# A change to a kernel

A Trainium2 kernel in raw Bass. Each change is traced through the code before it is run; then its result is given, and at the end why.

## The inputs

From the reference program:

~~~python
D_MODEL = 1024
BATCH = 1
SEQ = 2048
DEPTH = 1
CHUNK = 64
ROPE_THETA = 10000.0
EPS = 1e-6
NEG_INF = -1e30
ATT_HEAD_DIM = 64
ATT_WIDTH = D_MODEL // 2
ATT_HEADS = ATT_WIDTH // ATT_HEAD_DIM
ATT_KV_HEADS = ATT_HEADS // 4
ATT_GROUP = ATT_HEADS // ATT_KV_HEADS
KV_WIDTH = ATT_KV_HEADS * ATT_HEAD_DIM
WINDOW = 128
WINDOW_CHUNKS = WINDOW // CHUNK
WIN_KEYS = WINDOW_CHUNKS * CHUNK
HGRN_WIDTH = D_MODEL - ATT_WIDTH
HGRN_EXPAND = 128
HGRN_HEADS = HGRN_WIDTH // HGRN_EXPAND
HGRN_HEAD_K = HGRN_EXPAND
HGRN_HEAD_V = HGRN_WIDTH // HGRN_HEADS
D_MIX = ATT_WIDTH + HGRN_WIDTH
_IN_SIZES = (ATT_WIDTH, KV_WIDTH, KV_WIDTH, ATT_WIDTH,
             HGRN_WIDTH, HGRN_WIDTH, HGRN_WIDTH, HGRN_WIDTH)
P_IN = int(sum(_IN_SIZES))
SPLIT_POINTS = tuple(int(v) for v in np.cumsum(_IN_SIZES)[:-1])
kernel_name = "hybrid_swa_sink_hgrn2_block"
_drawn_inputs = setup_inputs
def setup_inputs(seed: int = 0) -> dict:
    key = jax.random.key(seed)
    ks = jax.random.split(key, 8)
    x = jax.random.normal(ks[0], (BATCH, SEQ, D_MODEL), jnp.float32)
    w_norm_pre = 1.0 + 0.01 * jax.random.normal(ks[1], (DEPTH, D_MODEL), jnp.float32)
    w_in = jax.random.normal(ks[2], (DEPTH, D_MODEL, P_IN), jnp.float32) * D_MODEL ** -0.5
    attn_sinks = 0.5 * jax.random.normal(ks[3], (DEPTH, ATT_HEADS), jnp.float32)
    hgrn_lb = 0.1 * jax.random.normal(ks[4], (DEPTH + 1, HGRN_WIDTH), jnp.float32)
    hgrn_norm = 1.0 + 0.01 * jax.random.normal(ks[5], (DEPTH, HGRN_HEAD_V), jnp.float32)
    w_out = jax.random.normal(ks[6], (DEPTH, D_MIX, D_MODEL), jnp.float32) * D_MIX ** -0.5
    w_norm_post = 1.0 + 0.01 * jax.random.normal(ks[7], (DEPTH, D_MODEL), jnp.float32)
    return {"x": x, "w_norm_pre": w_norm_pre, "w_in": w_in, "attn_sinks": attn_sinks,
            "hgrn_lb": hgrn_lb, "hgrn_norm": hgrn_norm, "w_out": w_out,
            "w_norm_post": w_norm_post}
def setup_inputs(seed=0):
    import zlib
    import numpy as np
    out = dict(_drawn_inputs(seed))
    spreads = {}
    factors = {'w_norm_pre': 3.397, 'attn_sinks': 64.0, 'hgrn_norm': 37.797, 'w_norm_post': 46.243}
    for name, (base, spread) in spreads.items():
        noise = np.random.default_rng([zlib.crc32(name.encode()), seed]).standard_normal(out[name].shape)
        drawn = base * np.exp(spread * noise) if base else spread * noise
        out[name] = __import__('jax').numpy.asarray(drawn.astype(out[name].dtype))
    for name, factor in factors.items():
        out[name] = (out[name] * factor).astype(out[name].dtype)
    return out
~~~

## The kernel

This version passes the check below. Parts that the changes do not touch are left out, as marked.

~~~python
import math
from contextlib import ExitStack
import numpy as np
import concourse.bass as bass
from concourse import mybir
FP32 = mybir.dt.float32
FP32R = mybir.dt.float32r
INT32 = mybir.dt.int32
ALU = mybir.AluOpType
ACT = mybir.ActivationFunctionType
AX = mybir.AxisListType
P = 128
SEQ, D_MODEL = 2048, 1024
N = 512
TILES = SEQ // N
KT = D_MODEL // P
CHUNK = 64
CHUNKS = N // CHUNK
PAIRS = N // P
HEADS = 4
QT = 4
EPS = 1e-6
NEG_INF = -1e30
SCALE = 0.125
ROPE_THETA = 10000.0
K_TILE, V_TILE = 0, 1
# ... lines 27 to 29 left out
WT = OUT0 + KT
ROPE_TILES = [K_TILE] + [Q0 + j for j in range(QT)]
RAW_SLOTS = 4
SPLIT_SLOT = [s for r in (4, 4, 4, 4, 4, 4, 4, 3, 3) for s in range(r)]
SPLIT_SLOT = SPLIT_SLOT * (TILES - 1) + [w % 4 for w in range(WT)]
assert len(SPLIT_SLOT) == TILES * WT and OUT0 == 26
SCORES0 = Z0 + 2
PAIR0 = H0 + 3
XSQ = [s for s in range(PAIR0 + 3, OUT0) if (s - 1 - H0) % 4 != 0][:KT]
MIXA = {SCORES0 + CHUNKS + 3: (0, 1), SCORES0 + CHUNKS + 4: (2, 3)}
H_PARTS = {OUT0 + 1: (0, 1, 2), OUT0 + 2: (3, 4, 5), OUT0 + 3: (6, 7)}
XSUM = 2
V_TURN = 4
LAST = [(b, k) for ks in (range(KT - 2), range(KT - 2, KT)) for b in (0, 1) for k in ks] + [(b, k) for b in (2, 3) for k in range(KT)]
def forget(h):
    return H0 + 4 * h
def query(h):
    return H0 + 4 * h + 1
def value(h):
    return H0 + 4 * h + 2
def gate(h):
    return H0 + 4 * h + 3
def before(i):
    return next((j for j in range(i - 1, -1, -1) if SPLIT_SLOT[j] == SPLIT_SLOT[i]), None)
def split_at(s):
    return [w for w in (s + 2, s + 3) if w - s == (2 if w % WT in (0, 1, 2, 31, 32, 33) else 3)]
def splits(t, s):
    return [t * WT + w for w in split_at(s) if 2 < t * WT + w < FRESH]
LATE = 6
FRESH = WT + LATE
DVE_LOW = range(3, FRESH)
FIRST_SPLIT = 2
ENTRY = [(w, k - lag, part) for first, last in ((0, 4), (4, 6), (6, 8)) for w in (K_TILE, V_TILE)
         for k in range(first, last + 1) for lag, part in ((0, 0), (1, 1), (1, 2)) if first <= k - lag < last]
Y_POOL = (0, 2)
class Count:
    def __init__(self, sem, per_tile):
        self.sem, self.per_tile = sem, per_tile
    def start(self, engine):
        engine.sem_inc(self.sem, self.per_tile)
    def after(self, tile, i):
        assert -self.per_tile <= i < self.per_tile
        return tile * self.per_tile + (self.per_tile + i + 1)
def hybrid_block(nc, x, x_rows, weights, cos, sin, vectors, w_post, squares, out, kept):
    ctx = ExitStack()
    with ctx:
        def sb(name, shape, dt=FP32):
            return ctx.enter_context(nc.sbuf_tensor(name, [P] + shape, dt))
        def sem(name):
            return ctx.enter_context(nc.semaphore(name))
# ... lines 80 to 93 left out
        q_mid, k_mid = sb("q_mid", [N]), sb("k_mid", [N])
        v_r, z_r, h_mix = sb("v_r", [N]), sb("z_r", [N]), sb("h_mix", [N])
# ... lines 96 to 98 left out
        kv_tok = sb("kv_tok", [2, N])
# ... lines 100 to 104 left out
        ones_r = sb("ones_r", [P], FP32R)
        ones = ones_r[:, :].bitcast(FP32)
        sq_in = sb("sq_in", [2, P])
        ident = sq_in[:, 0, :]
# ... lines 109 to 122 left out
        o_sq, o_scale = v_r, v_r
        o_sq_hi, o_sq_lo = mix_hi[:, KT - 1, :], mix_lo[:, KT - 1, :]
# ... lines 125 to 128 left out
        bank = [ctx.enter_context(nc.psum_tensor(f"bank{i}", [P, N], FP32)) for i in range(4)]
        head_b = bank[3]
        score_b, turn_b = (ctx.enter_context(nc.psum_tensor(n, [P, 2, N], FP32)) for n in ("score_b", "turn_b"))
        sum_b, att_o, value_b = turn_b[:, 0, :], turn_b[:, 0, :], turn_b[:, 1, :]
        def acc(w):
            return bank[w % 3]
# ... lines 135 to 141 left out
        stored = [sem(f"stored{i}") for i in range(2)]
        def count(name, per_tile):
            return Count(sem(name), per_tile)
        tile_done = count("tile_done", WT - 2)
        x_summed, y_done, values_turned = count("x_summed", 1), count("y_done", 8), count("values_turned", 1)
        scored, turned, weighed = (count(n, PAIRS) for n in ("scored", "turned", "weighed"))
        k_turned, v_turned, a_done, u_done = (count(n, HEADS) for n in ("k_turned", "v_turned", "a_done", "u_done"))
        o_done, o_summed = count("o_done", HEADS), count("o_summed", HEADS)
        hi_split, swapped = count("hi_split", WT), count("swapped", len(ROPE_TILES))
        gate_ln, gate_sig = (count(n, QT + HEADS) for n in ("gate_ln", "gate_sig"))
        f_ln, f_sig, f_log, f_exp = (count(n, HEADS) for n in ("f_ln", "f_sig", "f_log", "f_exp"))
        p_exp, p_turned, v_win_ready = count("p_exp", PAIRS), count("p_turned", PAIRS), count("v_win_ready", 1)
        k_ready, v_ready, o_squared, o_rstd = (count(n, HEADS) for n in ("k_ready", "v_ready", "o_squared", "o_rstd"))
        mixa_hi, mixh_hi = count("mixa_hi", QT), count("mixh_hi", HEADS)
        x_squared, h_hi_done = count("x_squared", KT), count("h_hi_done", KT)
        y_squared, x_rstd, y_rstd = count("y_squared", 8), count("x_rstd", 1), count("y_rstd", 4)
        act_step = count("act_step", 2 * (QT + HEADS) + 2 * HEADS + HEADS + 1 + 4)
        tile_read = count("tile_read", OUT0)
        roped = count("roped", len(ROPE_TILES))
        gate_arg = count("gate_arg", QT + HEADS)
        f_gate, f_scan = count("f_gate", HEADS), count("f_scan", HEADS)
        a_masked, state_done, o_gated, head_mixed = (count(n, HEADS) for n in ("a_masked", "state_done", "o_gated", "head_mixed"))
        m_sub, p_inv, gated = (count(n, PAIRS) for n in ("m_sub", "p_inv", "gated"))
# ... lines 165 to 171 left out
        lo_split = count("lo_split", WT)
# ... lines 173 to 178 left out
        def loaded(sems, uses, tile, i, n=1):
            return (sems, tile * (16 * n * uses) + 16 * n * (i + 1))
        def wait_raw(engine, i):
            engine.wait_ge(w_loaded[i % RAW_SLOTS], 16 * (i // RAW_SLOTS + 1))
        def uses(slot, start, end):
            return SPLIT_SLOT[start:end].count(slot)
        def wait_saved(engine, i):
            slot = SPLIT_SLOT[i]
            engine.wait_ge(w_saved[slot], 32 * uses(slot, LATE, min(i, FRESH)))
        def wait_slot(engine, i):
            if before(i) is None:
                return
            tile, v = divmod(before(i), WT)
            if v in (OUT0 + 3, WT - 1):
                engine.wait_ge(y_done.sem, y_done.after(tile, 3 if v == OUT0 + 3 else 7))
            else:
                engine.wait_ge(tile_done.sem, tile_done.after(tile, v - (v > OUT0 + 3)))
        def wait_split(engine, tile, w):
            slot, i = SPLIT_SLOT[tile * WT + w], tile * WT + w
            if i < FRESH:
                engine.wait_ge(lo_split.sem, lo_split.after(tile, w))
            else:
                engine.wait_ge(w_ready[slot], 32 * uses(slot, FRESH, i + 1))
        def chunk(c, n=1):
            return slice(c * CHUNK, (c + n) * CHUNK)
        def by_pair(ap):
            return ap.rearrange("p (q n) -> p q n", q=PAIRS)
        def pair(p):
            return slice(p * P, (p + 1) * P)
        block = ctx.enter_context(nc.Block())
        @block.sync
        def _(sp):
            def load_x(tile, k):
                if k == 0:
                    sp.wait_ge(h_lo_done.sem, h_lo_done.after(tile - 1, -1))
                    sp.wait_ge(x_squared.sem, x_squared.after(tile - 1, -1))
                    sp.wait_ge(finished.sem, finished.after(tile - 2, -1))
                    sp.wait_ge(finished_pool.sem, finished_pool.after(tile - 2, -1))
                sp.dma_start(x_in[:, k:k + 2, :],
                             x[bass.ts(tile, P), k * N:(k + 2) * N].rearrange("p (k n) -> p k n", n=N)).then_inc(x_quarter[k // 2], 16)
            def load_raw(i):
                if i >= RAW_SLOTS:
                    sp.wait_ge(lo_split.sem, lo_split.after(0, 0) + i - RAW_SLOTS)
                w, slot = i % WT, i % RAW_SLOTS
                sp.dma_start(w_raw[:, slot, :, :],
                             weights[w * P:(w + 1) * P, :].rearrange("p (k m) -> p k m", k=KT)).then_inc(w_loaded[slot], 16)
            def save_split(i):
                w, slot = i % WT, SPLIT_SLOT[i]
                sp.wait_ge(lo_split.sem, lo_split.after(0, 0) + i)
                for part, rows in ((w_hi, kept[0]), (w_lo, kept[1])):
                    sp.dma_start(rows[w * P:(w + 1) * P, :].rearrange("p (k m) -> p k m", k=KT),
                                 part[:, slot, :, :].bitcast(FP32)).then_inc(w_saved[slot], 16)
            def load_split(tile, w):
                slot = SPLIT_SLOT[tile * WT + w]
                wait_slot(sp, tile * WT + w)
                wait_saved(sp, tile * WT + w)
                for part, rows in ((w_hi, kept[0]), (w_lo, kept[1])):
                    sp.dma_start(part[:, slot, :, :].bitcast(FP32),
                                 rows[w * P:(w + 1) * P, :].rearrange("p (k m) -> p k m", k=KT)).then_inc(w_ready[slot], 16)
            def load_tables(t):
                sp.wait_ge(roped.sem, roped.after(t - 1, -1))
                sp.dma_start(cos_t[:, :], cos[bass.ts(t, P), :]).then_inc(tables_loaded, 16)
                sp.dma_start(sin_t[:, :], sin[bass.ts(t, P), :]).then_inc(tables_loaded, 16)
            def load_residual(t, half):
                k = half * KT // 2
                if t + 1 < TILES:
                    sp.wait_ge(h_lo_done.sem, h_lo_done.after(t + 1, k + KT // 2 - 1))
                else:
                    sp.wait_ge(h_lo_done.sem, h_lo_done.after(t, -1))
                    sp.wait_ge(x_squared.sem, x_squared.after(t, -1))
                    sp.wait_ge(finished.sem, finished.after(t - 1, -1))
                    sp.wait_ge(finished_pool.sem, finished_pool.after(t - 1, -1))
                sp.dma_start(x_in[:, k:k + KT // 2, :].rearrange("p (b h) n -> p b (h n)", h=2),
                             x_rows[bass.ds(t * N + half * 2 * P, 2 * P), :].rearrange("(b p) f -> p b f", p=P)).then_inc(res_loaded, 16)
            sp.dma_start(vec[:, :], vectors).then_inc(vec_loaded, 16)
            sp.dma_start(x_in[:, 0, :], x[0:P, 0:N]).then_inc(x_head, 16)
# ... lines 255 to 284 left out
                sp.dma_start(out[bass.ds((TILES - 1) * N + b * P, P), cols[0] * N:(cols[-1] + 1) * N].rearrange("p (h n) -> p h n", n=N),
                              q_gate[:, 2 * b + cols[0]:2 * b + cols[-1] + 1, :]).then_inc(stored[b // 2], 16)
            sp.wait_ge(stored[0], 32 * (TILES + 1))
            sp.wait_ge(stored[1], 48 * TILES + 32)
        @block.tensor
        def _(pe):
            for c in (tile_done, x_summed, y_done, values_turned, scored, turned, weighed, k_turned, v_turned, a_done, u_done, o_done, o_summed):
                c.start(pe)
            def sum_x(tile):
                pe.wait_ge(y_read.sem, y_read.after(tile, -4))
                pe.wait_ge(x_added.sem, x_added.after(tile, KT - 2))
                pe.matmul(sum_b, ones, x_acc[:, :], start=True, stop=True).then_inc(x_summed.sem, 1)
            def products(t, w, m, last):
                k, part = m // 3, m % 3
                s = SPLIT_SLOT[t * WT + w]
                stationary, moving = ((w_hi, h_hi), (w_lo, h_hi), (w_hi, h_lo))[part]
                mm = pe.matmul(acc(w)[:, :], stationary[:, s, k, :], moving[:, k, :],
                               start=(m == 0), stop=(m == 3 * KT - 1), skip_group_check=True)
                if last:
                    mm.then_inc(tile_done.sem, 1)
            def out_product(t, half, k, b, part):
                w = OUT0 + 4 * half + k // 2
                mix, weight = ((mix_hi, w_hi), (mix_lo, w_hi), (mix_hi, w_lo))[part]
                mm = pe.matmul(y_bank[half][b][:, :], mix[:, k, b * P:(b + 1) * P],
                               weight[:, SPLIT_SLOT[t * WT + w], (k % 2) * 4:(k % 2) * 4 + 4, :].rearrange("p a m -> p (a m)"),
                               start=(k == 0 and part == 0), stop=(k == KT - 1 and part == 2), skip_group_check=True)
                if k == KT - 1 and part == 2:
                    mm.then_inc(y_done.sem, 1)
                return mm
            def scores(t, q):
                if q == 0:
                    pe.wait_ge(roped.sem, roped.after(t, QT))
                    pe.wait_ge(y_read.sem, y_read.after(t, -1))
                else:
                    pe.wait_ge(m_sub.sem, m_sub.after(t, q - 1))
                for odd in range(2):
                    for hp in range(2):
                        for g in range(2):
                            half = slice(64 * g, 64 * g + 64)
                            mm = pe.matmul(score_b[:, g, pair(2 * odd + hp)],
                                           queries[half, hp, 2 * q + odd, :, :].rearrange("p j n -> p (j n)"),
                                           k_slots[half, q:q + PAIRS + odd + 1:PAIRS + odd, :], start=True, stop=True)
                mm.then_inc(scored.sem, 1)
            def turn(t, q):
                pe.wait_ge(gated.sem, gated.after(t, q - 1))
                pe.wait_ge(p_normed.sem, p_normed.after(t, q))
                for b in range(8):
                    for j in range(2):
                        half = slice(64 * j, 64 * j + 64)
                        mm = pe.transpose(turn_b[:, j, chunk(b)], probs[half, b, :], ident[half, half])
                mm.then_inc(turned.sem, 1)
            def weigh(t, q):
                pe.wait_ge(p_turned.sem, p_turned.after(t, q))
                if q == 0:
                    pe.wait_ge(v_win_ready.sem, v_win_ready.after(t, 0))
                for odd in range(2):
                    for g in range(2):
                        i = 4 * g + 2 * odd
                        mm = pe.matmul(att_o[64 * g:64 * g + 64, 2 * P * odd:2 * P * (odd + 1)], v_win[:, 2 * q + odd, 64 * g:64 * g + 64],
                                       probs_t[:, i:i + 2, :].rearrange("p h n -> p (h n)"), start=True, stop=True)
                mm.then_inc(weighed.sem, 1)
            def turn_values(t):
                pe.wait_ge(tile_read.sem, tile_read.after(t, V_TILE))
                pe.wait_ge(y_read.sem, y_read.after(t, -2))
                for p in range(PAIRS):
                    mm = pe.transpose(value_b[:, pair(p)], v_t[:, pair(p)], ident)
                mm.then_inc(values_turned.sem, 1)
            def turn_keys(t, h):
                pe.wait_ge(k_mid_done.sem, k_mid_done.after(t, h))
                pe.wait_ge(o_rstd.sem, o_rstd.after(t, h - 1))
                for p in range(PAIRS):
                    mm = pe.transpose(head_b[:, pair(p)], k_mid[:, pair(p)], ident)
                mm.then_inc(k_turned.sem, 1)
            def turn_inputs(t, h):
                pe.wait_ge(k_ready.sem, k_ready.after(t, h))
                pe.wait_ge(tile_read.sem, tile_read.after(t, value(h)))
                for p in range(PAIRS):
                    mm = pe.transpose(head_b[:, pair(p)], v_r[:, pair(p)], ident)
                mm.then_inc(v_turned.sem, 1)
            def head_scores(t, h):
                pe.wait_ge(v_ready.sem, v_ready.after(t, h))
                for p in range(PAIRS):
                    mm = pe.matmul(head_b[:, pair(p)], k_mid[:, pair(p)], q_mid[:, pair(p)], start=True, stop=True)
                mm.then_inc(a_done.sem, 1)
            def head_states(t, h):
                pe.wait_ge(a_masked.sem, a_masked.after(t, h))
                for p in range(PAIRS):
                    mm = pe.matmul(head_b[:, pair(p)], kv_tok[:, 0, pair(p)], kv_tok[:, 1, pair(p)], start=True, stop=True)
                mm.then_inc(u_done.sem, 1)
            def head_out(t, h):
                pe.wait_ge(state_done.sem, state_done.after(t, h))
                for p in range(PAIRS):
                    pe.matmul(head_b[:, pair(p)], kv_tok[:, 1, pair(p)], a_t[:, pair(p)],
                              start=True, stop=False, skip_group_check=True)
                    mm = pe.matmul(head_b[:, pair(p)], read_state[:, p, :], q_mid[:, pair(p)],
                                   start=False, stop=True, skip_group_check=True)
                mm.then_inc(o_done.sem, 1)
            def head_sum(t, h):
                pe.wait_ge(o_low.sem, o_low.after(t, h))
                pe.wait_ge(o_gated.sem, o_gated.after(t, h))
                pe.matmul(head_b[:, :], ones_r[:, :], o_sq_hi, start=True, stop=False, skip_group_check=True)
                pe.matmul(head_b[:, :], ones_r[:, :], o_sq_lo, start=False, stop=True,
                          skip_group_check=True).then_inc(o_summed.sem, 1)
            def between(t, w, m):
                q, odd = divmod(w - SCORES0, 2)
                if w == XSUM and m == (0 if t else 8):
                    pe.wait_ge(stored[1], 32)
                    sum_x(t)
                if w == V_TURN and m == 12:
                    turn_values(t)
                if m == 4 and not odd:
                    if 0 <= q < PAIRS:
                        scores(t, q)
                    if 1 <= q <= PAIRS:
                        turn(t, q - 1)
                for h in range(HEADS):
                    if w == gate(h) and m == 4:
                        turn_keys(t, h)
                    if w == gate(h) and m == 10:
                        turn_inputs(t, h)
                    if w == gate(h) and m == 17:
                        head_scores(t, h)
                    if w == gate(h) + 1 and m == 8:
                        head_states(t, h)
                    if w == gate(h) + 2 and m == 12:
                        head_out(t, h)
                    if w == gate(h) + 3 and m == 20:
                        head_sum(t, h)
                if m == 17 and not odd and 1 <= q <= PAIRS:
                    weigh(t, q - 1)
            pe.wait_ge(dve_setup, 1)
            for i in range(8):
                pe.matmul(head_b[:, 0:P], ones, ones, start=True, stop=True)
            for t in range(TILES):
                if t == 0:
                    for w, k, part in ENTRY:
                        if k == 0 and part == 0:
                            pe.wait_ge(y_read.sem, y_read.after(0, (2, 3)[w] - 8))
                            pe.wait_ge(hi_split.sem, hi_split.after(0, w))
                        if k == 0 and part == 1:
                            wait_split(pe, 0, w)
# ... lines 426 to 430 left out
                for w in range(0 if t else V_TILE + 1, OUT0):
# ... lines 432 to 434 left out
                    else:
                        pe.wait_ge(tile_read.sem, tile_read.after(t, w - 3))
                    for m in range(3 * KT):
                        if w == 0 and m % 3 == 0:
                            pe.wait_ge(h_lo_done.sem, h_lo_done.after(t, m // 3))
                        between(t, w, m)
                        products(t, w, m, m == 3 * KT - 1)
                pe.wait_ge(mixa_lo.sem, mixa_lo.after(t, QT - 1))
                order = [(2 * w + i, b) for w in range(3) for b in range(4) for i in range(2)] + [(KT - 2, b) for b in range(4)]
                step = 3 * (KT - 1)
                for i, (k, b) in enumerate(order):
                    for part in range(3):
                        between(t, OUT0 + (3 * i + part) // step, (3 * i + part) % step)
                        if part == 0 and i % 8 == 0:
                            wait_split(pe, t, OUT0 + i // 8)
                        if part == 0 and k == 0 and b:
                            pe.wait_ge(tile_read.sem, tile_read.after(t, OUT0 - 4 + b))
                        if part == 0 and i % 8 == 0 and k == KT - 2:
                            pe.wait_ge(mixh_lo.sem, mixh_lo.after(t, HEADS - 2))
                        mm = out_product(t, 0, k, b, part)
                    if i % 8 == 7:
                        mm.then_inc(tile_done.sem, 1)
                pe.wait_ge(mixh_lo.sem, mixh_lo.after(t, HEADS - 1))
                for b in range(4):
                    for part in range(3):
                        mm = out_product(t, 0, KT - 1, b, part)
                if t + 1 < TILES:
                    for w in range(4):
# ... lines 463 to 467 left out
                        if w < 3:
                            mm.then_inc(tile_done.sem, 1)
                else:
                    for b, k in LAST:
                        if b == 0 and k % 2 == 0:
                            wait_split(pe, t, OUT0 + 4 + k // 2)
                        for part in range(3):
                            out_product(t, 1, k, b, part)
        @block.scalar
        def _(act):
            for c in (hi_split, swapped, gate_ln, gate_sig, f_ln, f_sig, f_log, f_exp, p_exp, p_turned, v_win_ready, k_ready, v_ready,
                      o_squared, o_rstd, mixa_hi, mixh_hi, x_squared, h_hi_done, y_squared, x_rstd, y_rstd, act_step):
                c.start(act)
            act.preload_act_table_set("natural_log_exp_and_others")
            for i in range(2):
                act.dma_start(sq_in[:, i, :], squares[:, i * P:(i + 1) * P]).then_inc(stored[1], 16)
            links = [0]
            def then(tile, instruction):
                instruction.then_inc(act_step.sem, 1)
                act.wait_ge(act_step.sem, act_step.after(tile, links[0]))
                links[0] += 1
            def split_hi(i):
                wait_slot(act, i)
                wait_saved(act, i)
                wait_raw(act, i)
                act.activation(w_hi[:, SPLIT_SLOT[i], :, :], w_raw[:, i % RAW_SLOTS, :, :], ACT.Copy).then_inc(hi_split.sem, 1)
            def log1p_exp(tile, src, dst):
                then(tile, act.activation(dst, src, ACT.Abs))
                then(tile, act.activation(dst, dst, ACT.Exp, scale=-1.0))
                return act.activation(dst, dst, ACT.Ln, bias=1.0)
            def gate_first(t, i):
                act.wait_ge(tile_read.sem, tile_read.after(t, Z0 + i if i < QT else gate(i - QT)))
                act.wait_ge(gate_done.sem, gate_done.after(t, i - 1))
                log1p_exp(t, g_b[:, :], g_a[:, :]).then_inc(gate_ln.sem, 1)
            def gate_second(t, i):
                act.wait_ge(gate_arg.sem, gate_arg.after(t, i))
                act.activation(g_a[:, :], g_a[:, :], ACT.Exp).then_inc(gate_sig.sem, 1)
            def exp_scores(t, q):
                act.wait_ge(m_sub.sem, m_sub.after(t, q))
                act.activation(sink_d[:, :], sink_d[:, :], ACT.Exp, scale=SCALE)
                act.activation(probs[:, :, :], probs[:, :, :], ACT.Exp, scale=SCALE).then_inc(p_exp.sem, 1)
            def rstd(tile, src, dst, width, bias=eps[:, :]):
                then(tile, act.activation(dst, src, ACT.Ln, scale=1.0 / width, bias=bias))
                return act.activation(dst, dst, ACT.Exp, scale=-0.5)
            def square_x(tile, k):
                act.wait_ge(x_quarter[k // 2], 16 * (tile + 1))
                if k:
                    act.wait_ge(x_added.sem, x_added.after(tile, k - 2))
                dst = x_acc if k == 0 else x_sq
                act.activation(dst[:, :], x_in[:, k, :], ACT.Square).then_inc(x_squared.sem, 1)
            def round_h(tile, k):
                act.activation(h_hi[:, k, :], x_in[:, k, :], ACT.Copy, scale=w_pre[:, k:k + 1]).then_inc(h_hi_done.sem, 1)
            def square_y(t, half, b):
                i = 4 * half + b
                act.wait_ge(y_done.sem, y_done.after(t, i))
                act.wait_ge(y_squared.sem, y_squared.after(t, i - 1))
                act.activation(f_c[:, :], y_bank[half][b][:, :], ACT.Square, accum_out=y_sq[:, i:i + 1]).then_inc(y_squared.sem, 1)
# ... lines 525 to 540 left out
            for t in range(TILES):
                links[0] = 0
                for s in range(WT):
# ... lines 544 to 546 left out
                    if s == XSUM:
                        act.wait_ge(x_summed.sem, x_summed.after(t, 0))
                        rstd(t, sum_b, x_scale[:, :], D_MODEL).then_inc(x_rstd.sem, 1)
                    for k in H_PARTS.get(s, ()) if t + 1 < TILES else ():
                        round_h(t + 1, k)
# ... lines 552 to 554 left out
                    if s - 1 in ROPE_TILES:
                        r = ROPE_TILES.index(s - 1)
                        dst = (f_b, f_d)[r % 2]
                        act.wait_ge(tile_done.sem, tile_done.after(t, s - 1))
                        act.wait_ge(roped.sem, roped.after(t, r - 2))
                        act.wait_ge(k_mid_done.sem, k_mid_done.after(t, -1))
                        for b in range(4):
                            copy = act.activation(dst[32 * b:32 * b + 32, :], acc(s - 1)[32 * (b ^ 1):32 * (b ^ 1) + 32, :], ACT.Copy)
                        copy.then_inc(swapped.sem, 1)
                    if z is not None:
                        gate_first(t, z)
                    if kind == 0:
                        act.wait_ge(tile_read.sem, tile_read.after(t, forget(h)))
                        log1p_exp(t, f_b[:, :], f_a[:, :]).then_inc(f_ln.sem, 1)
                    if kind == 1:
                        act.wait_ge(f_scan.sem, f_scan.after(t, h))
                        act.activation(f_b[:, :], f_c[:, :], ACT.Exp, scale=-1.0)
                        act.activation(to_mid[:, h % 2, :], g_mid[:, :], ACT.Exp)
                        act.activation(to_end[:, h % 2, :], by_pair(f_c[:, :])[:, :, P - 1], ACT.Exp)
                        act.activation(f_d[:, :], f_c[:, :], ACT.Exp).then_inc(f_exp.sem, 1)
                    if kind == 3:
                        gate_first(t, QT + h)
                    for head in range(HEADS):
                        if s == gate(head):
                            act.wait_ge(k_turned.sem, k_turned.after(t, head))
                            act.activation(kv_tok[:, 0, :], head_b[:, :], ACT.Copy).then_inc(k_ready.sem, 1)
                    if not odd and 1 <= q <= PAIRS:
                        act.wait_ge(turned.sem, turned.after(t, q - 1))
                        act.activation(probs_t[:, :, :].rearrange("p b (j n) -> p j b n", j=2),
                                       turn_b[:, :, :].rearrange("p j (b n) -> p j b n", b=8), ACT.Copy).then_inc(p_turned.sem, 1)
                    for head in range(HEADS):
                        if s == gate(head):
                            act.wait_ge(v_turned.sem, v_turned.after(t, head))
                            act.activation(kv_tok[:, 1, :], head_b[:, :], ACT.Copy).then_inc(v_ready.sem, 1)
                    if z is not None:
                        gate_second(t, z)
                    if kind == 0:
                        act.wait_ge(f_arg.sem, f_arg.after(t, h))
                        act.activation(f_a[:, :], f_a[:, :], ACT.Exp).then_inc(f_sig.sem, 1)
                    if kind == 3:
                        gate_second(t, QT + h)
                    for head in range(HEADS):
                        if s == gate(head) + 4:
                            act.wait_ge(head_mixed.sem, head_mixed.after(t, head))
                            act.activation(mix_hi[:, QT + head, :], h_mix[:, :], ACT.Copy).then_inc(mixh_hi.sem, 1)
                    for i in splits(t, s) if s != K_TILE + 1 else ():
                        split_hi(i)
                    if not odd and 0 <= q < PAIRS:
                        exp_scores(t, q)
                    if kind == 0:
                        act.wait_ge(f_gate.sem, f_gate.after(t, h))
                        act.activation(f_b[:, :], f_b[:, :], ACT.Ln).then_inc(f_log.sem, 1)
                    for head in range(HEADS):
                        if s == gate(head) + 2:
                            act.wait_ge(o_done.sem, o_done.after(t, head))
                            act.activation(o_sq_hi, head_b[:, :], ACT.Square)
                            act.activation(o_sq[:, :], head_b[:, :], ACT.Square).then_inc(o_squared.sem, 1)
                        if s == gate(head) + 3:
                            act.wait_ge(o_summed.sem, o_summed.after(t, head))
                            rstd(t, head_b[:, :], o_scale[:, :], P).then_inc(o_rstd.sem, 1)
                    if s == V_TURN + 1:
                        turned_v = by_pair(value_b)
                        act.wait_ge(values_turned.sem, values_turned.after(t, 0))
                        act.activation(v_win[0:64, 0::2, :], turned_v[0:64, :, :], ACT.Copy)
                        act.activation(v_win[64:128, 2::2, :], turned_v[64:128, 0:PAIRS - 1, :], ACT.Copy)
                        act.activation(v_win[:, 1::2, :], turned_v, ACT.Copy).then_inc(v_win_ready.sem, 1)
                    for j in MIXA.get(s, ()):
                        act.wait_ge(gated.sem, gated.after(t, PAIRS - 1))
                        act.activation(mix_hi[:, j, :], q_gate[:, QT + j, :], ACT.Copy).then_inc(mixa_hi.sem, 1)
                    if s in XSQ and t + 1 < TILES:
                        square_x(t + 1, XSQ.index(s))
# ... lines 626 to 628 left out
                for b in range(4):
# ... lines 630 to 632 left out
                    act.wait_ge(y_squared.sem, y_squared.after(t, 4 + b))
                    rstd(t, y_sq[:, 4 + b:5 + b], y_scale[:, b:b + 1], D_MODEL, y_bias[:, b:b + 1]).then_inc(y_rstd.sem, 1)
                if t + 1 < TILES:
                    for b, cols in ((0, (0, 1)), (1, (0, 1)), (2, (0, 1)), (3, (0,)), (3, (1,))):
# ... lines 637 to 649 left out
            def then(tile, instruction):
                instruction.then_inc(dve_step.sem, 1)
                dve.wait_ge(dve_step.sem, dve_step.after(tile, links[0]))
                links[0] += 1
            def low_h(tile, k):
                dve.wait_ge(h_hi_done.sem, h_hi_done.after(tile, k))
                dve.scalar_tensor_tensor(h_lo[:, k, :], x_in[:, k, :], w_pre[:, k:k + 1], h_hi[:, k, :],
                                         ALU.mult, ALU.subtract).then_inc(h_lo_done.sem, 1)
            def split_lo(i):
                dve.wait_ge(hi_split.sem, hi_split.after(0, 0) + i)
                if i in (DVE_LOW.start, DVE_LOW.stop):
                    dve.wait_ge(lo_split.sem, lo_split.after(0, 0) + i - 1)
                s = SPLIT_SLOT[i]
                dve.tensor_tensor(w_lo[:, s, :, :], w_raw[:, i % RAW_SLOTS, :, :], w_hi[:, s, :, :], ALU.subtract).then_inc(lo_split.sem, 1)
# ... lines 664 to 695 left out
            def per_chunk(ap):
                return ap.rearrange("p (c n) -> p c n", n=CHUNK)
# ... lines 698 to 716 left out
            def gate_scale(t, w, i):
                dve.wait_ge(tile_done.sem, tile_done.after(t, w))
                dve.wait_ge(gate_done.sem, gate_done.after(t, i - 1))
                dve.tensor_tensor(g_b[:, :], acc(w)[:, :], x_scale[:, :], ALU.mult).then_inc(tile_read.sem, 1)
            def gate_first(t, i):
                dve.wait_ge(gate_ln.sem, gate_ln.after(t, i))
                dve.scalar_tensor_tensor(g_a[:, :], g_b[:, :], 0.0, g_a[:, :], ALU.min, ALU.subtract).then_inc(gate_arg.sem, 1)
            def gate_second(t, i, dst):
                dve.wait_ge(gate_sig.sem, gate_sig.after(t, i))
                if i < QT:
                    dve.tensor_tensor(dst, g_b[:, :], g_a[:, :], ALU.mult).then_inc(gate_done.sem, 1)
                else:
                    dve.scalar_tensor_tensor(dst, g_b[:, :], w_head, g_a[:, :], ALU.mult, ALU.mult).then_inc(gate_done.sem, 1)
            def mask_head(t, h):
                dve.wait_ge(a_done.sem, a_done.after(t, h))
                dve.tensor_scalar(read_state[:, 0, :], carry[:, h, :], to_mid[:, h % 2, 0:1], None, ALU.mult)
                dve.copy_predicated(by_pair(a_t[:, :]), causal.unsqueeze(1).broadcast_to([P, PAIRS, P]),
                                    by_pair(head_b[:, :])).then_inc(a_masked.sem, 1)
# ... lines 735 to 748 left out
            def gate_head(t, h):
                dve.wait_ge(gate_done.sem, gate_done.after(t, QT + h))
                dve.wait_ge(o_squared.sem, o_squared.after(t, h))
                dve.tensor_tensor(h_mix[:, :], head_b[:, :], z_r[:, :], ALU.mult).then_inc(o_gated.sem, 1)
            def mix_head(t, h):
                dve.wait_ge(o_rstd.sem, o_rstd.after(t, h))
                dve.wait_ge(o_gated.sem, o_gated.after(t, h))
                dve.tensor_tensor(h_mix[:, :], h_mix[:, :], o_scale[:, :], ALU.mult).then_inc(head_mixed.sem, 1)
# ... lines 757 to 778 left out
            def softmax_sums(t, q):
                dve.wait_ge(p_exp.sem, p_exp.after(t, q))
                dve.wait_ge(p_normed.sem, p_normed.after(t, q - 1))
                then(t, dve.reduce_sum(s_sum[:, :], probs[:, :, :], axis=AX.X))
                then(t, dve.tensor_tensor(s_sum[:, :], s_sum[:, :], sink_d[:, :], ALU.add))
                dve.reciprocal(s_inv[:, :], s_sum[:, :]).then_inc(p_inv.sem, 1)
            def copy_y(t, half, b):
                dve.wait_ge(y_squared.sem, y_squared.after(t, 4 * half + b))
                dve.tensor_tensor(q_gate[:, 2 * b + half, :], y_bank[half][b][:, :], w_post_t[:, half, :], ALU.mult).then_inc(y_read.sem, 1)
# ... lines 788 to 886 left out
        def _(pool):
            for c in (lo_split, k_mid_done, o_low, p_normed, mixa_lo, mixh_lo, x_added,
                      y_scaled, finished_pool):
                c.start(pool)
            def split_lo(i):
                pool.wait_ge(hi_split.sem, hi_split.after(0, 0) + i)
                if i in (DVE_LOW.start, DVE_LOW.stop):
                    pool.wait_ge(lo_split.sem, lo_split.after(0, 0) + i - 1)
                s = SPLIT_SLOT[i]
                pool.tensor_tensor(w_lo[:, s, :, :], w_raw[:, i % RAW_SLOTS, :, :], w_hi[:, s, :, :], ALU.subtract).then_inc(lo_split.sem, 1)
            def norm_probs(t, q):
                pool.wait_ge(p_inv.sem, p_inv.after(t, q))
                pool.tensor_tensor(probs[:, :, :], probs[:, :, :], s_inv[:, :].unsqueeze(2).broadcast_to([P, 8, P]),
                                   ALU.mult).then_inc(p_normed.sem, 1)
            def add_x(tile, k):
                pool.wait_ge(x_squared.sem, x_squared.after(tile, k))
                pool.wait_ge(x_added.sem, x_added.after(tile, k - 2))
                pool.tensor_tensor(x_acc[:, :], x_acc[:, :], x_sq[:, :], ALU.add).then_inc(x_added.sem, 1)
            pool.memset(carry[:, :, :], 0.0)
            pool.memset(k_t[:, 0, PAIRS, :], 0.0)
            pool.memset(v_win[:, 0, :], 0.0)
            pool.memset(a_t[:, :], 0.0)
            pool.memset(probs[:, :, :].rearrange("p (g c h) m -> p g c h m", g=2, c=2)[:, :, 0, :, CHUNK:], NEG_INF).then_inc(pool_setup, 1)
            pool.wait_ge(lo_split.sem, lo_split.after(0, 2))
            for t in range(TILES):
                for s in range(WT):
                    q, odd = divmod(s - SCORES0, 2)
                    h_of, kind = divmod(s - 1 - H0, 4) if H0 < s <= OUT0 else (0, None)
                    if s - 1 in XSQ[1:] and t + 1 < TILES:
                        add_x(t + 1, XSQ.index(s - 1))
                    for j in MIXA.get(s - 1, ()):
                        pool.wait_ge(mixa_hi.sem, mixa_hi.after(t, j))
                        pool.tensor_tensor(mix_lo[:, j, :], q_gate[:, QT + j, :], mix_hi[:, j, :], ALU.subtract).then_inc(mixa_lo.sem, 1)
                    for h in range(HEADS):
                        if s == gate(h) + 3:
                            pool.wait_ge(o_squared.sem, o_squared.after(t, h))
                            pool.tensor_tensor(o_sq_lo, o_sq[:, :], o_sq_hi, ALU.subtract).then_inc(o_low.sem, 1)
                        if s == gate(h) + 5 and h < HEADS - 1:
                            pool.wait_ge(mixh_hi.sem, mixh_hi.after(t, h))
                            pool.tensor_tensor(mix_lo[:, QT + h, :], h_mix[:, :], mix_hi[:, QT + h, :],
                                               ALU.subtract).then_inc(mixh_lo.sem, 1)
                    if odd and 0 <= q < PAIRS:
                        norm_probs(t, q)
                    for i in splits(t, s):
                        if i not in DVE_LOW:
                            split_lo(i)
                    if kind == 1:
                        pool.wait_ge(f_exp.sem, f_exp.after(t, h_of))
                        pool.wait_ge(a_done.sem, a_done.after(t, h_of - 1))
                        pool.tensor_tensor(k_mid[:, :], f_a[:, :], f_b[:, :], ALU.mult).then_inc(k_mid_done.sem, 1)
                pool.wait_ge(y_read.sem, y_read.after(t, 3))
                pool.wait_ge(res_loaded, t * 32 + 32)
                for b in Y_POOL:
                    y = q_gate[:, 2 * b, :]
                    pool.wait_ge(y_rstd.sem, y_rstd.after(t, b))
                    pool.tensor_tensor(y, y, y_scale[:, b:b + 1].broadcast_to([P, N]), ALU.mult).then_inc(y_scaled.sem, 1)
                    pool.wait_ge(y_scaled.sem, y_scaled.after(t, b // 2))
                    pool.tensor_tensor(y, y, x_in[:, 2 * b, :], ALU.add).then_inc(finished_pool.sem, 1)
def weight_tiles(w_in, w_out):
    head = lambda start, j: slice(start + 64 * j, start + 64 * j + 64)
# ... lines 947 to 957 left out
def rope_tables():
    half = 32
    inv = np.float32(ROPE_THETA) ** (-np.arange(half, dtype=np.float32) / np.float32(half))
    angle = inv[:, None] * np.arange(SEQ, dtype=np.float32)[None, :]
    cos, sin = np.cos(angle), np.sin(angle)
    cos, sin = np.concatenate([cos] * 4, axis=0), np.concatenate([-sin, sin, -sin, sin], axis=0)
    tiled = lambda a: np.ascontiguousarray(a.reshape(P, TILES, N).transpose(1, 0, 2).reshape(TILES * P, N), dtype=np.float32)
    return tiled(cos), tiled(sin)
def kernel(x, w_norm_pre, w_in, attn_sinks, hgrn_lb, hgrn_norm, w_out, w_norm_post):
# ... lines 967 to 985 left out
    aps = [nc.dram_tensor(name, a.shape, FP32, kind="ExternalInput").ap() for name, a in arrays.items()]
    out = nc.dram_tensor("out", (SEQ, D_MODEL), FP32, kind="ExternalOutput").ap()
    kept = [nc.dram_tensor(f"kept_{part}", (WT * P, KT * P), FP32, kind="Internal").ap() for part in ("hi", "lo")]
# ... lines 989 to 992 left out
~~~

## The check

Each version is built for the chip and then run in the instruction-level simulator with its race detector on. The run must end, and the outputs must be finite and agree with the reference within bounds. A version can fail by a data race, a semaphore race, a deadlock, NaN or inf, wrong values, a read of memory that it has not written, or a refusal by the build. The simulator fills memory that was never written with NaN and refuses most reads of bytes that still belong to an earlier tile.

## Change 1, to the kernel above

~~~diff
--- before.py
+++ after.py
@@ -36,7 +36,7 @@
 SCORES0 = Z0 + 2
 PAIR0 = H0 + 3
 XSQ = [s for s in range(PAIR0 + 3, OUT0) if (s - 1 - H0) % 4 != 0][:KT]
-MIXA = {SCORES0 + CHUNKS + 3: (0, 1), SCORES0 + CHUNKS + 4: (2, 3)}
+MIXA = {SCORES0 + CHUNKS + 4: (0, 1), SCORES0 + CHUNKS + 5: (2, 3)}
 H_PARTS = {OUT0 + 1: (0, 1, 2), OUT0 + 2: (3, 4, 5), OUT0 + 3: (6, 7)}
 XSUM = 2
 V_TURN = 4
@@ -145,13 +145,13 @@
         tile_done = count("tile_done", WT - 2)
         x_summed, y_done, values_turned = count("x_summed", 1), count("y_done", 8), count("values_turned", 1)
         scored, turned, weighed = (count(n, PAIRS) for n in ("scored", "turned", "weighed"))
-        k_turned, v_turned, a_done, u_done = (count(n, HEADS) for n in ("k_turned", "v_turned", "a_done", "u_done"))
+        kv_turned, a_done, u_done = (count(n, HEADS) for n in ("kv_turned", "a_done", "u_done"))
         o_done, o_summed = count("o_done", HEADS), count("o_summed", HEADS)
         hi_split, swapped = count("hi_split", WT), count("swapped", len(ROPE_TILES))
         gate_ln, gate_sig = (count(n, QT + HEADS) for n in ("gate_ln", "gate_sig"))
         f_ln, f_sig, f_log, f_exp = (count(n, HEADS) for n in ("f_ln", "f_sig", "f_log", "f_exp"))
         p_exp, p_turned, v_win_ready = count("p_exp", PAIRS), count("p_turned", PAIRS), count("v_win_ready", 1)
-        k_ready, v_ready, o_squared, o_rstd = (count(n, HEADS) for n in ("k_ready", "v_ready", "o_squared", "o_rstd"))
+        kv_ready, o_squared, o_rstd = (count(n, HEADS) for n in ("kv_ready", "o_squared", "o_rstd"))
         mixa_hi, mixh_hi = count("mixa_hi", QT), count("mixh_hi", HEADS)
         x_squared, h_hi_done = count("x_squared", KT), count("h_hi_done", KT)
         y_squared, x_rstd, y_rstd = count("y_squared", 8), count("x_rstd", 1), count("y_rstd", 4)
@@ -288,7 +288,7 @@
             sp.wait_ge(stored[1], 48 * TILES + 32)
         @block.tensor
         def _(pe):
-            for c in (tile_done, x_summed, y_done, values_turned, scored, turned, weighed, k_turned, v_turned, a_done, u_done, o_done, o_summed):
+            for c in (tile_done, x_summed, y_done, values_turned, scored, turned, weighed, kv_turned, a_done, u_done, o_done, o_summed):
                 c.start(pe)
             def sum_x(tile):
                 pe.wait_ge(y_read.sem, y_read.after(tile, -4))
@@ -317,6 +317,9 @@
                     pe.wait_ge(y_read.sem, y_read.after(t, -1))
                 else:
                     pe.wait_ge(m_sub.sem, m_sub.after(t, q - 1))
+                for h in range(HEADS):
+                    if gate(h) + 1 == SCORES0 + 2 * q:
+                        pe.wait_ge(kv_ready.sem, kv_ready.after(t, h))
                 for odd in range(2):
                     for hp in range(2):
                         for g in range(2):
@@ -349,24 +352,23 @@
                 for p in range(PAIRS):
                     mm = pe.transpose(value_b[:, pair(p)], v_t[:, pair(p)], ident)
                 mm.then_inc(values_turned.sem, 1)
-            def turn_keys(t, h):
+            def head_scores(t, h):
                 pe.wait_ge(k_mid_done.sem, k_mid_done.after(t, h))
+                pe.wait_ge(tile_read.sem, tile_read.after(t, value(h)))
+                pe.wait_ge(m_sub.sem, m_sub.after(t, PAIRS - 1 if gate(h) >= SCORES0 + CHUNKS else (gate(h) - SCORES0) // 2))
                 pe.wait_ge(o_rstd.sem, o_rstd.after(t, h - 1))
-                for p in range(PAIRS):
-                    mm = pe.transpose(head_b[:, pair(p)], k_mid[:, pair(p)], ident)
-                mm.then_inc(k_turned.sem, 1)
-            def turn_inputs(t, h):
-                pe.wait_ge(k_ready.sem, k_ready.after(t, h))
-                pe.wait_ge(tile_read.sem, tile_read.after(t, value(h)))
-                for p in range(PAIRS):
-                    mm = pe.transpose(head_b[:, pair(p)], v_r[:, pair(p)], ident)
-                mm.then_inc(v_turned.sem, 1)
-            def head_scores(t, h):
-                pe.wait_ge(v_ready.sem, v_ready.after(t, h))
+                for a, src in enumerate((k_mid, v_r)):
+                    for p in range(PAIRS):
+                        for j in range(2):
+                            half = slice(64 * j, 64 * j + 64)
+                            mm = pe.transpose(score_b[:, j, chunk(PAIRS * a + p)], src[half, pair(p)], ident[half, half])
+                mm.then_inc(kv_turned.sem, 1)
+                pe.wait_ge(o_gated.sem, o_gated.after(t, h - 1))
                 for p in range(PAIRS):
                     mm = pe.matmul(head_b[:, pair(p)], k_mid[:, pair(p)], q_mid[:, pair(p)], start=True, stop=True)
                 mm.then_inc(a_done.sem, 1)
             def head_states(t, h):
+                pe.wait_ge(kv_ready.sem, kv_ready.after(t, h))
                 pe.wait_ge(a_masked.sem, a_masked.after(t, h))
                 for p in range(PAIRS):
                     mm = pe.matmul(head_b[:, pair(p)], kv_tok[:, 0, pair(p)], kv_tok[:, 1, pair(p)], start=True, stop=True)
@@ -381,9 +383,8 @@
                 mm.then_inc(o_done.sem, 1)
             def head_sum(t, h):
                 pe.wait_ge(o_low.sem, o_low.after(t, h))
-                pe.wait_ge(o_gated.sem, o_gated.after(t, h))
-                pe.matmul(head_b[:, :], ones_r[:, :], o_sq_hi, start=True, stop=False, skip_group_check=True)
-                pe.matmul(head_b[:, :], ones_r[:, :], o_sq_lo, start=False, stop=True,
+                pe.matmul(score_b[:, 1, :], ones_r[:, :], o_sq_hi, start=True, stop=False, skip_group_check=True)
+                pe.matmul(score_b[:, 1, :], ones_r[:, :], o_sq_lo, start=False, stop=True,
                           skip_group_check=True).then_inc(o_summed.sem, 1)
             def between(t, w, m):
                 q, odd = divmod(w - SCORES0, 2)
@@ -398,19 +399,15 @@
                     if 1 <= q <= PAIRS:
                         turn(t, q - 1)
                 for h in range(HEADS):
-                    if w == gate(h) and m == 4:
-                        turn_keys(t, h)
-                    if w == gate(h) and m == 10:
-                        turn_inputs(t, h)
-                    if w == gate(h) and m == 17:
+                    if w == gate(h) and m == 8:
                         head_scores(t, h)
                     if w == gate(h) + 1 and m == 8:
                         head_states(t, h)
-                    if w == gate(h) + 2 and m == 12:
+                    if w == gate(h) + 2 and m == 8:
                         head_out(t, h)
-                    if w == gate(h) + 3 and m == 20:
+                    if w == gate(h) + 3 and m == 18:
                         head_sum(t, h)
-                if m == 17 and not odd and 1 <= q <= PAIRS:
+                if m == 20 and not odd and 1 <= q <= PAIRS:
                     weigh(t, q - 1)
             pe.wait_ge(dve_setup, 1)
             for i in range(8):
@@ -440,6 +437,7 @@
                         between(t, w, m)
                         products(t, w, m, m == 3 * KT - 1)
                 pe.wait_ge(mixa_lo.sem, mixa_lo.after(t, QT - 1))
+                pe.wait_ge(kv_ready.sem, kv_ready.after(t, HEADS - 1))
                 order = [(2 * w + i, b) for w in range(3) for b in range(4) for i in range(2)] + [(KT - 2, b) for b in range(4)]
                 step = 3 * (KT - 1)
                 for i, (k, b) in enumerate(order):
@@ -475,7 +473,7 @@
                             out_product(t, 1, k, b, part)
         @block.scalar
         def _(act):
-            for c in (hi_split, swapped, gate_ln, gate_sig, f_ln, f_sig, f_log, f_exp, p_exp, p_turned, v_win_ready, k_ready, v_ready,
+            for c in (hi_split, swapped, gate_ln, gate_sig, f_ln, f_sig, f_log, f_exp, p_exp, p_turned, v_win_ready, kv_ready,
                       o_squared, o_rstd, mixa_hi, mixh_hi, x_squared, h_hi_done, y_squared, x_rstd, y_rstd, act_step):
                 c.start(act)
             act.preload_act_table_set("natural_log_exp_and_others")
@@ -574,18 +572,15 @@
                         act.activation(f_d[:, :], f_c[:, :], ACT.Exp).then_inc(f_exp.sem, 1)
                     if kind == 3:
                         gate_first(t, QT + h)
-                    for head in range(HEADS):
-                        if s == gate(head):
-                            act.wait_ge(k_turned.sem, k_turned.after(t, head))
-                            act.activation(kv_tok[:, 0, :], head_b[:, :], ACT.Copy).then_inc(k_ready.sem, 1)
                     if not odd and 1 <= q <= PAIRS:
                         act.wait_ge(turned.sem, turned.after(t, q - 1))
                         act.activation(probs_t[:, :, :].rearrange("p b (j n) -> p j b n", j=2),
                                        turn_b[:, :, :].rearrange("p j (b n) -> p j b n", b=8), ACT.Copy).then_inc(p_turned.sem, 1)
                     for head in range(HEADS):
                         if s == gate(head):
-                            act.wait_ge(v_turned.sem, v_turned.after(t, head))
-                            act.activation(kv_tok[:, 1, :], head_b[:, :], ACT.Copy).then_inc(v_ready.sem, 1)
+                            act.wait_ge(kv_turned.sem, kv_turned.after(t, head))
+                            act.activation(kv_tok[:, :, :].rearrange("p a (b j n) -> p j (a b) n", j=2, n=CHUNK),
+                                           score_b[:, :, :].rearrange("p j (b n) -> p j b n", n=CHUNK), ACT.Copy).then_inc(kv_ready.sem, 1)
                     if z is not None:
                         gate_second(t, z)
                     if kind == 0:
@@ -611,7 +606,7 @@
                             act.activation(o_sq[:, :], head_b[:, :], ACT.Square).then_inc(o_squared.sem, 1)
                         if s == gate(head) + 3:
                             act.wait_ge(o_summed.sem, o_summed.after(t, head))
-                            rstd(t, head_b[:, :], o_scale[:, :], P).then_inc(o_rstd.sem, 1)
+                            rstd(t, score_b[:, 1, :], o_scale[:, :], P).then_inc(o_rstd.sem, 1)
                     if s == V_TURN + 1:
                         turned_v = by_pair(value_b)
                         act.wait_ge(values_turned.sem, values_turned.after(t, 0))
~~~

### Trace

**Step 1. Hunks in order.**
- MIXA: keys move from 19, 20 to 20, 21.
- Counters: `k_turned`/`v_turned` become `kv_turned`; `k_ready`/`v_ready` become `kv_ready`.
- `c.start` lists follow the renames.
- `scores`: a new wait on `kv_ready` when gate(h)+1 equals SCORES0+2q.
- `turn_keys` and `turn_inputs` merge into `head_scores`. Sixteen half transposes go to `score_b`, with waits on `m_sub` and `o_gated(h-1)`.
- `head_states`: waits on `kv_ready`.
- `head_sum`: output goes to `score_b[:, 1, :]`; the `o_gated(h)` wait is gone.
- `between`: new m values 8, 8, 8, 18, and `weigh` at 20.
- Before `order`: a wait on `kv_ready(t, 3)`.
- Scalar: one combined copy `score_b` to `kv_tok`; `rstd` reads `score_b[:, 1, :]`.

**Step 2. Constants.** OUT0 = 26, with 16 head tiles, gives H0 = 10. QT = 4 gives Z0 = 6, SCORES0 = 8, WT = 34. gate = 13, 17, 21, 25; value = 12, 16, 20, 24. `scores` runs at w = 8, 10, 12, 14; `turn` and `weigh` at 10, 12, 14, 16. The new condition in `scores` holds only for h = 0, q = 3 (14 = 14).

**Step 3. Are the transposes and the copy right?** `src[half, pair(p)]` is [64,128], so its transpose is [128,64], the width of `chunk(4a+p)`. The eight chunks fill 512 columns, one bank per j. Rows 0-63 go to bank j=0 and rows 64-127 to j=1. The PSUM page warns about two row tiles in one bank; here each row tile has its own. The copy sends `score_b[:, j, (4a+p)*64+n]` to `kv_tok[:, a, p*128+j*64+n]`. Group (a b) has strides 512 and 128 with b = 4, so it merges into 8 steps of 128. Both sides are [128,2,8,64]. For token partition and feature j*64+n this equals the old full transpose. Everything is fp32 and ScalarE may read PSUM, so the operands are legal.

**Step 4. Does `head_scores` overwrite live `score_b` data?** For h = 0 at w = 13 it waits `m_sub(t, (13-8)//2 = 2)`, and the last scores written were q = 2 at w = 12. `m_sub` was already the release used by `scores(q+1)`. For h = 1, 2, 3 (17, 21, 25, all at least 16) it waits `m_sub(t, 3)`. The previous `head_sum(h-1)` result is read by `rstd`, whose end is `o_rstd(h-1)`, also waited. No open reader remains.

**Step 5. Can later writers hit the kv data before the copy?** `scores(t,3)` at w = 14 waits `kv_ready(t,0)`. For h = 1 to 3 the next writer is `head_sum(h)` at gate+3, after `head_states` at gate+1 waited `kv_ready(h)`. After h = 3 come the output products, behind the new `kv_ready(t, 3)` wait.

**Step 6. `head_sum` in `score_b[:, 1, :]`.** For h = 0 at w = 16, m = 18, are scores q = 3 consumed? `turn(t,3)` at w = 16, m = 4 waited `p_normed(3)`, which follows `p_inv`, `p_exp` and `m_sub(3)`. Head 3 sums at w = 28, while half 0 products are accumulating. Is `y_bank[0]` using this bank? The `y_bank` list is left out. The waits give hints: b = 1, 2, 3 wait for tile reads 23, 24, 25, so they are acc banks 2, 0, 1. `sum_b` waits y_read index 4, `value_b` index 6, `scores` index 7. So half 1 holds turn_b's banks, and with `head_b` one `score_b` bank; the other is `y_bank[0][0]`. No printed line gives which score bank that is. Natural order makes it bank 0, the one guarded by the new wait. This remains a dependence on an unseen line.

**Step 7. Half 1 against head 3.** All half 1 products follow `pe.wait_ge(mixh_lo.sem, mixh_lo.after(t, HEADS - 1))`. That needs `head_mixed(3)`, hence `o_rstd(3)` and `o_gated(3)`. Both `score_b[:, 1]` and `head_b` are drained by then.

**Step 8. Removed waits.** `o_gated(h)` protected `head_b` from the sum. The sum has left `head_b`; the next `head_b` writer is the `head_scores(h+1)` matmul, after `o_gated(h)`. `rstd` still writes `o_scale` (v_r) after `o_summed`, hence after Pool's `o_low` read. `mix_head` itself waits both `o_rstd` and `o_gated`. `v_ready` and `k_ready` guarded `kv_tok`; their reader `head_states` now waits `kv_ready`, and `head_out` follows it.

**Step 9. `kv_tok` rewrite.** The ScalarE copy for h waits `kv_turned(h)`, attached to the last transpose. That transpose is behind `head_out(h-1)`, and the TensorE page states that matmuls complete in program order. The old readers are finished. `k_mid` is rewritten by Pool after `a_done(h)`, which now sits behind both the transposes and the matmul. `v_r` is next written by ScalarE's square after `o_done(h)`, later still.

**Step 10. `head_b` sharing.** `head_scores` writes it, `mask_head` reads after `a_done`, and `head_states` waits `a_masked`. ScalarE squares it, then `gate_head` reads after `o_squared`, so two engines do not meet in the bank. `carry_head` is left out; its `state_done` contract with `head_out` is unchanged.

**Step 11. Cycles, first head.** PE at w = 13, m = 8 needs `k_mid_done(0)` (Pool s = 12), `tile_read(12)` (DVE), and `m_sub(2)`, which ScalarE already needs in `exp_scores` at s = 12. ScalarE s = 13 copies after `kv_turned`. PE at w = 14 then needs `kv_ready(0)`, whose copy precedes any ScalarE work for s = 14.

**Step 12. Cycles, middle and last.** At w = 16 `head_sum(0)` now comes before `weigh(3)`. It needs `o_low(0)`: Pool s = 16, after `norm_probs(3)` at s = 15, which `turn(3)` already awaited, and `o_squared(0)` at ScalarE s = 15. Neither needs `weighed(3)`. At w = 17 `o_rstd(0)` comes from ScalarE s = 16 after `o_summed(0)`. For head 3, `between` has step 21: w = 28, m = 18 is 3i+part = 60, inside 84. All calls fire once.

**Step 13. Counters.** `after(t, h-1)` for h = 0, t = 0 is 4, met by the starting increment of 4. Each new counter gets one increment per head and four per tile, from one engine.

**Step 14. MIXA.** ScalarE runs 20 and 21, Pool runs 21 and 22. `gated(t,3)` needs `weighed(3)` at w = 16. Pool's `add_x` at s = 21 needs `x_squared` from ScalarE s = 20, which comes after that step's MIXA work and does not await Pool's MIXA. The consumer waits `mixa_lo` at w = 26.

**Step 15. Weighing.** No fault follows from the printed lines. The riskiest access is `head_sum` and the kv transposes in `score_b` while score, sum and output data share it. `o_rstd(h-1)`, `m_sub`, `kv_ready` and `mixh_lo(3)` close it, save for the unseen bank assignment in half 0. The version is expected to pass.

Verdict before the run: it passes the check (chance of passing: 84 in 100).

### Result

The version passed the check.

## Why change 1 passed

A near version failed with a data race:

~~~text
PsumBankConflict: PSUM bank conflict (core 0): PE WRITE(score_b) and the earlier Activation READ(score_b) both use PSUM bank 4, partitions 0-31, and nothing orders them: the earlier instruction is Activation instruction #179 and engine PE is only synchronized with Activation instructions through #177.
Prior Instruction I-5963 : ACT Activation wait:S[kv_turned]>=8 out=[dt.float32@kv_tok_set:[[1024, 128], [64, 2], [128, 8], [1, 64]]] in=[dt.float32@score_b_set:[[1024, 128], [1, 1024]], 0, 1, 0] func=ActivationFunctionType.Copy  update:S[kv_ready]++1
[cut]
~~~

From that version to this one:

~~~diff
--- before.py
+++ after.py
@@ -438,4 +438,5 @@
                         products(t, w, m, m == 3 * KT - 1)
                 pe.wait_ge(mixa_lo.sem, mixa_lo.after(t, QT - 1))
+                pe.wait_ge(kv_ready.sem, kv_ready.after(t, HEADS - 1))
                 order = [(2 * w + i, b) for w in range(3) for b in range(4) for i in range(2)] + [(KT - 2, b) for b in range(4)]
                 step = 3 * (KT - 1)
~~~

The tightest place is the start of the half 0 output products. `head_scores` now leaves head 3's transposes in `score_b`, and the Activation copy into `kv_tok` reads both of its banks. `head_states(t, 3)` waits for `kv_ready`, but `between` calls it at w = 26, m = 8, i.e. at i = 2, part 2. By then PE has issued the products of i = 0 and 1, both with b = 0, and two of i = 2, with b = 1.

The added `pe.wait_ge(kv_ready.sem, kv_ready.after(t, HEADS - 1))` sits ahead of them all. It is the only line that differs in the near version. There the message gives the reader as the Activation waiting `S[kv_turned]>=8`, which is `after(0, 3)` = 4 + 3 + 1, so head 3 of tile 0. The conflict is in bank 4. The PE writer's id is not printed; likely it is the first `out_product(0, 0, 0, 0, 0)`, with `y_bank[0][0]` on `score_b[:, 0, :]`, since four `bank` tensors precede `score_b`.

Before the change the head transposes used `head_b`, so `score_b` had no such reader there.

The rule comes from the PSUM page and the message: two engines on one bank and quadrant must be ordered. On a chip the unordered write could collide with the copy or spoil its data; not run.

The trace in hindsight. The forecast was right. Steps 5 and 6 decided it, naming the added wait as the guard of the half 0 products. Step 5 has one false part: "For h = 1 to 3 the next writer is `head_sum(h)` at gate+3, after `head_states` at gate+1 waited `kv_ready(h)`". That is true for h = 1 and 2. For h = 3 the products of i = 0 and 1 come first, before `head_states` at 3i + part = 8; step 5's next sentence does bring in the products and their wait. Step 6 guessed score bank 0 for `y_bank[0][0]` because `y_bank` is left out; bank 4 in the message supports it. Step 7 rests on a left-out writer of `mixh_lo(3)`, since Pool stops at h < 3; the pass settles that ordering for the simulator.

To carry over. When scratch data moves into a PSUM bank that later serves as an output accumulator, check that the last trip's reader is awaited before the first accumulating matmul, not merely before a consumer interleaved a few matmuls later.
